# A change to a kernel

A Trainium2 kernel in Tile for eight cores. Each change is traced through the code before it is run; then its result is given, and at the end why.

## The inputs

From the reference program:

~~~python
D_MODEL = 1024
BATCH = 1
SEQ = 1024
DEPTH = 1
HEAD_DIM = 64
N_ATTN_HEADS = 8
N_KV_GROUPS = 2
HEADS_PER_GROUP = N_ATTN_HEADS // N_KV_GROUPS
ATTN_WIDTH = N_ATTN_HEADS * HEAD_DIM
CONV_WIDTH = D_MODEL - ATTN_WIDTH
KV_WIDTH = N_KV_GROUPS * HEAD_DIM
N_BRANCH = 3
CMP_BLOCK = 32
CMP_STRIDE = 16
CMP_HIDDEN = 4 * HEAD_DIM
SEL_BLOCK = 64
SEL_TOPK = 16
WINDOW = 512
Q_BLOCK = 128
CONV_K = 3
D_FF = 4 * D_MODEL
IN_WIDTH = ATTN_WIDTH + 6 * KV_WIDTH + N_BRANCH * N_ATTN_HEADS + 3 * CONV_WIDTH
EPS = 1e-6
NEG = -1e30
FORCE_BONUS = 1e4
kernel_name = "nsa_shortconv_hymba_trunk"
_drawn_inputs = setup_float32
def setup_float32(seed: int = 0) -> dict:
    key = jax.random.key(0)
    ks = jax.random.split(key, 16)
    f32 = jnp.float32
    def nrm(k, shape, scale):
        return jax.random.normal(k, shape, f32) * scale
    return {
        'x': nrm(ks[0], (BATCH, SEQ, D_MODEL), 1.0),
        'g_mix_norm': 1.0 + nrm(ks[1], (DEPTH, D_MODEL), 0.02),
        'w_in': nrm(ks[2], (DEPTH, D_MODEL, IN_WIDTH), D_MODEL ** -0.5),
        'g_q': 1.0 + nrm(ks[3], (DEPTH, HEAD_DIM), 0.02),
        'g_k': 1.0 + nrm(ks[4], (DEPTH, N_BRANCH, HEAD_DIM), 0.02),
        'pe_cmp': nrm(ks[5], (DEPTH, 2, CMP_BLOCK, HEAD_DIM), 0.1),
        'w_cmp1': nrm(ks[6], (DEPTH, 2, CMP_BLOCK * HEAD_DIM, CMP_HIDDEN), (CMP_BLOCK * HEAD_DIM) ** -0.5),
        'b_cmp1': nrm(ks[7], (DEPTH, 2, CMP_HIDDEN), 0.01),
        'w_cmp2': nrm(ks[8], (DEPTH, 2, CMP_HIDDEN, HEAD_DIM), CMP_HIDDEN ** -0.5),
        'b_cmp2': nrm(ks[9], (DEPTH, 2, HEAD_DIM), 0.01),
        'conv_w': nrm(ks[10], (DEPTH, CONV_K, CONV_WIDTH), CONV_K ** -0.5),
        'g_out': 1.0 + nrm(ks[11], (DEPTH, D_MODEL), 0.02),
        'w_o': nrm(ks[12], (DEPTH, D_MODEL, D_MODEL), (2 * DEPTH * D_MODEL) ** -0.5),
        'g_ffn_norm': 1.0 + nrm(ks[13], (DEPTH, D_MODEL), 0.02),
        'w_up': nrm(ks[14], (DEPTH, D_MODEL, D_FF), D_MODEL ** -0.5),
        'w_down': nrm(ks[15], (DEPTH, D_FF, D_MODEL), (2 * DEPTH * D_FF) ** -0.5),
    }
def setup_float32(seed=0):
    import zlib
    import numpy as np
    out = dict(_drawn_inputs(seed))
    spreads = {}
    factors = {'g_mix_norm': 2.831,
     'g_q': 8.0,
     'g_k': 8.0,
     'b_cmp1': 8.0,
     'b_cmp2': 8.0,
     'g_out': 4.544,
     'g_ffn_norm': 4.103}
    for name, (base, spread) in spreads.items():
        noise = np.random.default_rng([zlib.crc32(name.encode()), seed]).standard_normal(out[name].shape)
        drawn = base * np.exp(spread * noise) if base else spread * noise
        out[name] = __import__('jax').numpy.asarray(drawn.astype(out[name].dtype))
    for name, factor in factors.items():
        out[name] = (out[name] * factor).astype(out[name].dtype)
    return out
def setup_inputs():
    return {k: jnp.asarray(v).astype(jnp.bfloat16) for k, v in setup_float32(0).items()}
~~~

## The kernel

This version passes the check below. Parts that the changes do not touch are left out, as marked.

~~~python
import numpy as np
import ml_dtypes
import concourse.bass as bass
from concourse import mybir
from concourse.libnrt import PhysicalAddress
from concourse.replica_groups import get_dma_mask_from_physical, logical_to_physical_core_id
BF = mybir.dt.bfloat16
F16 = mybir.dt.float16
F32 = mybir.dt.float32
AF = mybir.ActivationFunctionType
ALU = mybir.AluOpType
AX = mybir.AxisListType
POOL = mybir.EngineType.Pool
NEG = -1e30
EPS = 1e-6
MS = 128.0
OW = (256, 256, 256, 256)
PB = {"mp": 3, "sp": 2, "o": 2, "cv": 1}
def input_shard_spec():
    return {
        "w_cmp1": (None, "hbm", None, None),
        "pe_cmp": (None, "hbm", None, None),
        "b_cmp1": (None, "hbm", None),
        "w_cmp2": (None, "hbm", None, None),
        "b_cmp2": (None, "hbm", None),
        "conv_w": (None, None, "hbm"),
        "w_up": (None, None, "hbm"),
        "w_down": (None, "hbm", None),
    }
def _tables():
# ... lines 31 to 37 left out
    cf16 = np.concatenate([eye, blk], axis=1).astype(np.float16)
    n = np.arange(128)[:, None]
    t = np.arange(1024)[None, :]
    cm = np.where((16 * n + 31 <= t) & (n < 63), 0.0, NEG).astype(ml_dtypes.bfloat16)
    aug = np.zeros((8, 7, 3136), np.float32)
    flag = np.ones((8, 18, 1), np.float32)
    tt = np.arange(1024)
    ce = 16 * np.arange(64) + 31
    for r in range(8):
        a, s = r // 2, r % 2
        sl = 2.0 ** -(4 * s + a + 1)
        aug[r, 3:5, :1024] = 1.0
        aug[r, 5, :1024] = -sl * 128 * (tt // 128)
        aug[r, 6, :1024] = -sl * (tt % 128)
        for b, (lo, pos) in enumerate(((1024, tt), (2048, tt), (3072, ce))):
            w = len(pos)
            if b < 2:
                aug[r, b, lo : lo + w] = MS
            aug[r, 3, lo : lo + w] = sl * 128 * (pos // 128)
            aug[r, 4, lo : lo + w] = sl * (pos % 128)
            aug[r, 5:7, lo : lo + w] = 1.0
        if a == 0:
            flag[r, :2] = 0.0
    return cbf, cf16, cm, aug.astype(np.float16), flag
def _phys(arm, r):
    node = int(arm) // 128
    return logical_to_physical_core_id(arm.logical - arm.logical % 8 + r, node)
def _peer(arm, r):
    p = _phys(arm, r)
    pa = PhysicalAddress.from_phys(p)
    return dict(pid=pa.pnc, routing_id=pa.rid, dma_engine_mask=get_dma_mask_from_physical(arm.pa.phys, p))
def _masks(arm, src, dests):
    m = {d: get_dma_mask_from_physical(_phys(arm, src), _phys(arm, d)) for d in dests}
    small = min(m.values(), key=lambda v: bin(v).count("1"))
    rest = {v & ~small for v in m.values()} - {0}
    if any(v != small for v in m.values()) and len(rest) == 1:
        m = {d: small if v == small else v & ~small for d, v in m.items()}
    else:
        m = {d: small for d in dests}
    return m
def _fused(cc, arm, r, moves, sem):
    masks = _masks(arm, r, {d for d, _, _ in moves})
    out = []
    for mask in sorted(set(masks.values())):
        pieces = []
        for d, dst, src in moves:
            if masks[d] == mask:
                p = _peer(arm, d)
                to = bass.Dst(dst, rid=p["routing_id"], pnc=p["pid"], write_sem=sem.sem)
                pieces.append(([bass.Src(src)], [to]))
        out.append(bass.RemoteDMATransfer(pieces=pieces, dma_engine_mask=mask))
    cc.remote_dma_fused(out)
def _fused_incs(arm, r, group):
    return sum(bin(_masks(arm, q, group)[r]).count("1") for q in group)
def _incs(arm, senders):
    return sum(bin(get_dma_mask_from_physical(_phys(arm, r), arm.pa.phys)).count("1") for r in senders)
def kernel(tc, ins, outs):
    nc = tc.nc
    groups = [list(range(8))]
    tabs = _tables()
    d_cbf, d_cf16, d_cm, d_aug, d_flag = [
        nc.inline_tensor(t, name=f"tab{i}") for i, t in enumerate(tabs)
    ]
    nc.scalar.preload_act_table_set("natural_log_exp_and_others")
    pid = nc.sync.partition_id()
    pid_a = nc.scalar.partition_id()
    qa = pid // 2
    sh = pid % 2
    def rsqrt(out, in_, scale):
        nc.scalar.activation(out, in_, AF.Ln, bias=eps_t[0 : out.shape[0], :], scale=scale)
        nc.scalar.activation(out, out, AF.Exp, scale=-0.5)
    from contextlib import ExitStack
    with ExitStack() as es:
# ... lines 111 to 113 left out
        def T(shape, dt, name, tag=None):
            return sb.tile(shape, dt, name=name, tag=tag or name)
        def bank(name, tag, shape=(128, 512), dt=F32):
            return ps.tile(list(shape), dt, name=name, tag=tag, bufs=PB[tag])
        xt = T([128, 2, 1024], BF, "xt")
        xh = T([18, 1024], BF, "xh")
        xo = T([128, 1024], BF, "xo")
        wq = T([128, 8, 256], BF, "wq")
        wkk = T([128, 8, 2, 64], BF, "wkk")
        wv = T([128, 8, 140], BF, "wv")
        wc = T([128, 8, 128], BF, "wc")
        wcv = T([128, 8, 3, 256], BF, "wcv", tag="tg_wcv")
        cbf = T([128, 384], BF, "cbf")
        cf = T([128, 256], F16, "cf")
        cm = T([128, 1024], BF, "cm")
        flag = T([18, 1], F32, "flag")
        vecA = T([10, 128], BF, "vecA")
        vecB = T([41, 128], BF, "vecB")
        w1 = T([128, 16, 256], BF, "w1", tag="tg_w1")
        w2 = T([128, 2, 64], BF, "w2")
        wo = T([128, 8, 1024], BF, "wo")
        wup = T([128, 8, 2048], BF, "wup")
        wdn = T([128, 16, 1024], BF, "wdn")
        Qa = T([128, 1024], F16, "Qa")
        Ks = T([128, 1024], F16, "Ks")
        Kw = T([128, 1024], F16, "Kw")
        Kc = T([128, 128], F16, "Kc")
        V = T([128, 8, 2, 65], BF, "V")
        Vc = T([128, 65], BF, "Vc")
        G = T([128, 8, 3], F32, "G")
        cmp_in = T([64, 8, 16], F32, "cmp_in")
        cvT = T([128, 4, 128], BF, "cvT")
        at = T([128, 8, 64], BF, "at")
        h2p = T([128, 8, 128], BF, "h2p")
        prt = T([128, 1024], BF, "prt")
        ogs = [T([128, 8, w], BF, f"og{i}") for i, w in enumerate(OW)]
        eps_t = T([128, 1], F32, "eps")
        nc.vector.memset(eps_t[:], EPS)
        wz = T([128, 512], BF, "wz")
        nc.vector.memset(wz[:], 0.0)
        for t in (Ks, Qa, Kw):
            nc.vector.memset(t[64:128, :], 0.0)
        nc.vector.memset(Kc[:], 0.0)
        for og in ogs[:2]:
            nc.vector.memset(og[:], 0.0)
        ident = cbf[:, 0:128]
        idf = cf[:, 0:128]
        blk = cf[:, 128:256]
        x_d = ins["x"][0]
        wi = ins["w_in"][0].rearrange("(k p) f -> p k f", p=128)
        for t in range(2):
            nc.sync.dma_start(out=xt[:, t, :], in_=x_d[bass.ds(qa * 256 + 128 * t, 128), :])
        nc.sync.dma_start(out=wq[:], in_=wi[:, :, bass.ds(sh * 256, 256)])
        nc.sync.dma_start(out=xh[0:2, :], in_=x_d[bass.ds((qa * 256 + 1022) % 1024, 2), :])
        nc.sync.dma_start(out=xh[2:18, :], in_=x_d[bass.ds((qa * 256 + 256) % 1024, 16), :])
        for i, t in ((0, wkk), (1, wv)):
            for j in range(2):
                dst = wkk[:, :, j, :] if i == 0 else wv[:, :, 64 * j : 64 * j + 64]
                nc.sync.dma_start(out=dst, in_=wi[:, :, bass.ds(sh * 64 + 768 + 128 * (i + 2 * j), 64)])
        nc.sync.dma_start(out=wv[:, :, 128:140], in_=wi[:, :, bass.ds(sh * 12 + 1280, 12)])
        nc.sync.dma_start(out=flag[:], in_=d_flag[bass.ds(pid, 1)].rearrange("o p f -> (o p) f"))
        nc.sync.dma_start(out=wc[:], in_=wi[:, :, bass.ds(sh * 128 + 512, 128)])
        for i in range(2):
            nc.sync.dma_start(out=wcv[:, :, i, :], in_=wi[:, :, bass.ds(sh * 256 + 1304 + 512 * i, 256)])
        nc.scalar.dma_start(out=cbf[:], in_=d_cbf[:, :])
        nc.scalar.dma_start(out=cf[:], in_=d_cf16[:, :])
        aug = d_aug[bass.ds(pid_a, 1)].rearrange("o p f -> (o p) f")
        nc.scalar.dma_start(out=Ks[64:71, :], in_=aug[:, 1024:2048])
        nc.scalar.dma_start(out=Qa[64:71, :], in_=aug[:, 0:1024])
        nc.scalar.dma_start(out=Kw[64:71, :], in_=aug[:, 2048:3072])
        nc.scalar.dma_start(out=Kc[64:71, 0:64], in_=aug[:, 3072:3136])
        def rowA(n, src):
            k = src.shape[0]
            nc.gpsimd.dma_start(out=vecA[n : n + k, 0 : src.shape[1]], in_=src)
        def row(n, src, c0=0):
            k = src.shape[0]
            nc.gpsimd.dma_start(out=vecB[n : n + k, c0 : c0 + src.shape[1]], in_=src)
        rowA(0, ins["g_mix_norm"][0].rearrange("(k p) -> k p", p=128))
        nc.gpsimd.dma_start(
            out=vecA[8:9, :].rearrange("o (u d) -> o u d", u=2),
            in_=ins["g_q"][0:1, :].unsqueeze(1).to_broadcast([1, 2, 64]),
        )
        rowA(9, ins["g_k"][0:1, 1:3, :].rearrange("o b d -> o (b d)"))
        for og in ogs[2:]:
            nc.gpsimd.memset(og[:], 0.0)
        cc = es.enter_context(
            tc.collective(
                replica_groups=groups,
                shared_outs=[
                    t[:] for t in (Qa, Ks, Kw, V, G, cmp_in, cvT, at, h2p, prt, *ogs)
                ],
                sems=7 + 2 * len(OW),
            )
        )
        S_QK, S_V, S_CMP, S_CV, S_AT, S_H2, S_L = cc.sems[:7]
        S_PR = cc.sems[7 : 7 + len(OW)]
        S_OUT = cc.sems[7 + len(OW) :]
        row(25, ins["pe_cmp"][0, 0].rearrange("(i u) d -> i (u d)", u=2))
        row(22, ins["b_cmp1"][0].rearrange("o (j p) -> (o j) p", p=128))
        row(24, ins["b_cmp2"][0])
        row(24, ins["g_k"][0, 0:1, :], 64)
        row(16, ins["conv_w"][0].rearrange("t (j p) -> (t j) p", p=128))
        nc.gpsimd.dma_start(out=w2[:], in_=ins["w_cmp2"][0, 0].rearrange("(j p) d -> p j d", p=128))
        nc.gpsimd.dma_start(
            out=vecB[0:4, :].rearrange("a (s d) -> a s d", s=2),
            in_=ins["g_out"][0][0:512].rearrange("(s a d) -> a s d", s=2, a=4),
        )
        row(4, ins["g_out"][0][512:1024].rearrange("(k p) -> k p", p=128))
        row(8, ins["g_ffn_norm"][0].rearrange("(k p) -> k p", p=128))
        wo_d = ins["w_o"][0]
        wu_d = ins["w_up"][0].rearrange("(k p) f -> p k f", p=128)
        wd_d = ins["w_down"][0].rearrange("(k p) f -> p k f", p=128)
        def load_cmp(src):
            w1_d = ins["w_cmp1"][0, 0].rearrange("(i p) h -> p i h", p=128)
            nc.vector.tensor_copy(wcv[0:1, 0, 2, 0:1], src)
            nc.sync.dma_start(out=wcv[:, :, 2, :], in_=wi[:, :, bass.ds(sh * 256 + 2328, 256)])
            nc.vector.tensor_copy(w1[0:1, 0:16:8, 0:1], src.unsqueeze(1).to_broadcast([1, 2, 1]))
            for i in range(2):
                nc.sync.dma_start(out=w1[:, 8 * i : 8 * i + 8, :], in_=w1_d[:, 8 * i : 8 * i + 8, :])
        def load_wo(src):
            nc.gpsimd.tensor_copy(wo[0:1, 0:8:4, 0:1], src.unsqueeze(1).to_broadcast([1, 2, 1]))
            nc.gpsimd.tensor_copy(wo[64:65, 0, 0:1], src)
            for s in range(2):
                nc.sync.dma_start(
                    out=wo[64 * s : 64 * s + 64, 0:4, :],
                    in_=wo_d[256 * s : 256 * s + 256, :].rearrange("(a d) f -> d a f", d=64),
                )
            nc.sync.dma_start(out=wo[:, 4:8, :], in_=wo_d[512:1024, :].rearrange("(k p) f -> p k f", p=128))
            nc.sync.dma_start(out=xo[:], in_=x_d[bass.ds(pid * 128, 128), :])
        def load_up(eng, src, i0, i1):
            eng.tensor_copy(
                wup[0:1, 0, 256 * i0 : 256 * i1 : 256], src.to_broadcast([1, i1 - i0])
            )
            for i in range(i0, i1):
                nc.sync.dma_start(out=wup[:, :, 256 * i : 256 * i + 256], in_=wu_d[:, :, 256 * i : 256 * i + 256])
        def load_down(src):
            nc.gpsimd.tensor_copy(wdn[0:1, 0:16:2, 0:1], src.unsqueeze(1).to_broadcast([1, 8, 1]))
            for i in range(8):
                nc.sync.dma_start(out=wdn[:, 2 * i : 2 * i + 2, :], in_=wd_d[:, 2 * i : 2 * i + 2, :])
        es.enter_context(tc.manual_schedule())
        def warm(n, cols=512):
            w = bank("warm", "sp")
            for i in range(n):
                nc.tensor.matmul(w[:, 0:cols], wz[:, 0:128], wz[:, 0:cols], start=True, stop=True)
        warm(10)
        vps = bank("vps", "cv", (128, 1024), BF)
        nc.tensor.transpose(vps[:, 0:10], vecA[:], ident[0:10, 0:10])
        warm(9)
        vA = T([128, 10], F32, "vA")
        gq8 = T([128, 1], F32, "gq8")
        ss = T([128, 4], F32, "ss")
        rs = T([128, 3], F32, "rs")
        junk = T([128, 2, 1024], BF, "junk")
        hn = T([128, 2, 1024], F16, "hn", tag="tg_hn")
        hh = T([18, 1024], F16, "hh")
        hT = T([128, 8, 274], F16, "hT")
        vsrc = T([128, 2, 2, 65], BF, "vsrc")
        B = T([128, 3, 272], F16, "B")
        msr = T([128, 128], F16, "msr")
        nc.vector.memset(vsrc[:, :, :, 64:65], 1.0)
        nc.vector.memset(Vc[:, 0:64], 0.0)
        nc.vector.memset(Vc[:, 64:65], 1.0)
        nc.vector.memset(msr[:], 0.0)
        nc.vector.memset(msr[0:1, 0:64], MS)
        nc.gpsimd.memset(B[:], 0.0)
        sts, mhs = [], []
        for c in range(4):
            st = T([128, 2, 2, 2], F32, f"st{c}")
            nc.gpsimd.memset(st[:], -3e38)
            sts.append(st)
            mh = T([128, 2, 3], F16, f"mh{c}")
            nc.gpsimd.memset(mh[:], 0.0)
            mhs.append(mh)
        g_mix = vA[:, 0:8].unsqueeze(2)
        nc.scalar.activation(junk[:, 0, :], xt[:, 0, :], AF.Square, accum_out=ss[:, 0:1])
        nc.scalar.activation(junk[:, 1, 0:512], xt[:, 1, 0:512], AF.Square, accum_out=ss[:, 1:2])
        nc.vector.scalar_tensor_tensor(
            junk[:, 1, 512:1024], xt[:, 1, 512:1024], 1.0, xt[:, 1, 512:1024], ALU.mult, ALU.mult, accum_out=ss[:, 3:4]
        )
        rsqrt(rs[:, 0:1], ss[:, 0:1], 1.0 / 1024)
        nc.vector.tensor_tensor(ss[:, 1:2], ss[:, 1:2], ss[:, 3:4], ALU.add)
        nc.vector.tensor_copy(vA[:], vps[:, 0:10])
        nc.vector.tensor_scalar(gq8[:], vA[:, 8:9], 0.125, None, ALU.mult)
        rsqrt(rs[:, 1:2], ss[:, 1:2], 1.0 / 1024)
        for t in range(2):
            nc.vector.tensor_scalar(hn[:, t, :], xt[:, t, :], rs[:, t : t + 1], None, ALU.mult)
        for t in range(2):
            tpa = bank(f"tpa{t}", "mp", (128, 5, 128), F16)
            tpb = bank(f"tpb{t}", "o", (128, 3, 128), F16)
            for k in range(8):
                tp = tpa[:, k, :] if k < 5 else tpb[:, k - 5, :]
                nc.tensor.transpose(tp, hn[:, t, 128 * k : 128 * k + 128], idf)
            ts = slice(2 + 128 * t, 130 + 128 * t)
            nc.vector.tensor_tensor(hT[:, 0:5, ts], tpa[:], g_mix[:, 0:5].to_broadcast([128, 5, 128]), ALU.mult)
            for k in range(5, 8):
                nc.scalar.activation(hT[:, k, ts], tpb[:, k - 5, :], AF.Copy, scale=vA[:, k : k + 1])
            warm(3)
        QT = T([128, 2, 256], F16, "QT")
        KT = T([128, 256], F16, "KT")
        gsrc = T([128, 4, 2, 3], F32, "gsrc")
        gtmp = T([128, 2, 12], F32, "gtmp")
        vB = T([128, 41], F32, "vB")
        zs = [bank(f"z{m}", t) for m, t in enumerate(("mp", "mp", "sp"))]
        sqs = [wk.tile([128, 256], BF, name="sq", bufs=3) for _ in range(3)]
        rqs = [wk.tile([128, 256], F32, name="rq") for _ in range(3)]
        nrm = [None] * 3
        def proj(m, k0, k1):
            for k in range(k0, k1):
                w = wq[:, k, 128 * m : 128 * m + 128] if m < 2 else wkk[:, k].rearrange("p i d -> p (i d)")
                nc.tensor.matmul(zs[m][:, 0:256], w, hT[:, k, 2:258], start=(k == 0), stop=(k == 7))
        vgb = []
        def vproj(t, k0, k1):
            if t == 0:
                vgb.append(bank("vg", "o"))
            vg = vgb[0]
            for k in range(k0, k1):
                nc.tensor.matmul(
                    vg[:, 256 * t : 256 * t + 140],
                    hT[:, k, 2 + 128 * t : 130 + 128 * t],
                    wv[:, k, :],
                    start=(k == 0),
                    stop=(k == 7),
                )
        def qk_norm(m):
            nrm[m] = bank("nrm", "sp" if m == 2 else "o")
            nc.tensor.matmul(nrm[m][:, 0:256], blk, sqs[m][:], start=True, stop=True)
            rsqrt(rqs[m][:], nrm[m][:, 0:256], 1.0)
            dst, g = (QT[:, m, :], gq8[:]) if m < 2 else (KT[:], vA[:, 9:10])
            nc.vector.scalar_tensor_tensor(dst, zs[m][:, 0:256], g, rqs[m][:], ALU.mult, ALU.mult)
        def square(m):
            nc.scalar.activation(sqs[m][:], zs[m][:, 0:256], AF.Square)
        nc.vector.scalar_tensor_tensor(
            junk[0:18, 0, :], xh[:], 1.0, xh[:], ALU.mult, ALU.mult, accum_out=ss[0:18, 2:3]
        )
        proj(0, 0, 8)
        square(0)
        rsqrt(rs[0:18, 2:3], ss[0:18, 2:3], 1.0 / 1024)
        nc.vector.tensor_tensor(rs[0:18, 2:3], rs[0:18, 2:3], flag[:], ALU.mult)
        nc.vector.tensor_scalar(hh[:], xh[:], rs[0:18, 2:3], None, ALU.mult)
        proj(1, 0, 8)
        square(1)
        qk_norm(0)
        proj(2, 0, 8)
        square(2)
        qk_norm(1)
        vproj(0, 0, 8)
        tph = bank("tph", "mp", (128, 8, 18), F16)
        for k in range(8):
            nc.tensor.transpose(tph[:, k, :], hh[:, 128 * k : 128 * k + 128], idf[0:18, 0:18])
        nc.vector.tensor_tensor(hT[:, :, 258:274], tph[:, :, 2:18], g_mix.to_broadcast([128, 8, 16]), ALU.mult)
        nc.vector.tensor_tensor(hT[:, :, 0:2], tph[:, :, 0:2], g_mix.to_broadcast([128, 8, 2]), ALU.mult)
        qk_norm(2)
        vproj(1, 0, 8)
        vps2 = bank("vps2", "sp", (128, 1024), BF)
        nc.tensor.transpose(vps2[:, 0:41], vecB[:], ident[0:41, 0:41])
        load_cmp(KT[0:1, 0:1])
        vg = vgb[0]
        for t in range(2):
            nc.scalar.activation(
                vsrc[:, t, :, 0:64], vg[:, 256 * t : 256 * t + 128].rearrange("p (b d) -> p b d", b=2), AF.Copy
            )
        vg3 = vg[:].rearrange("p (t c) -> p t c", t=2)
        nc.vector.tensor_scalar(gtmp[:], vg3[:, :, 128:140], -80.0, None, ALU.max)
        nc.scalar.activation(gtmp[:], gtmp[:], AF.Exp, scale=-1.0)
        nc.vector.tensor_copy(vB[:], vps2[:, 0:41])
        nc.vector.tensor_copy(B[:, 2, 0:32].rearrange("p (i u) -> p i u", u=2)[:, :, 0], vB[:, 25:41])
        nc.vector.tensor_scalar(gtmp[:], gtmp[:], 1.0, None, ALU.add)
        nc.vector.reciprocal(
            gsrc[:].rearrange("p h t b -> p t h b"), gtmp[:].rearrange("p t (h b) -> p t h b", b=3)
        )
        cvs = T([128, 2, 2, 128], BF, "cvs")
        zt = {}
        zbank = [None]
        def cv_mm(j, i, h):
            if h == 0:
                zbank[0] = bank("zcv", "mp" if (j, i) == (0, 1) else "cv")
            z = zbank[0]
            for k in range(4 * h, 4 * h + 4):
                nc.tensor.matmul(
                    z[:, 0:258], wcv[:, k, i, 128 * j : 128 * j + 128], hT[:, k, 0:258], start=(k == 0), stop=(k == 7)
                )
            if h == 1:
                t = wk.tile([128, 258], F32, name=f"zt{i}", bufs=1)
                nc.scalar.activation(t[:], z[:, 0:258], AF.Copy)
                zt[i] = t
        def cv_gate():
            nc.gpsimd.tensor_tensor(zt[0][:], zt[1][:], zt[0][:], ALU.mult)
        def cv_post(j):
            ws = []
            for t in range(3):
                wt = wk.tile([128, 256], F32, name=f"cw{t}", bufs=1)
                nc.gpsimd.tensor_scalar(
                    wt[:], zt[0][:, t : t + 256], vB[:, 16 + 2 * t + j : 17 + 2 * t + j], None, ALU.mult
                )
                ws.append(wt)
            nc.gpsimd.tensor_tensor(ws[0][:], ws[0][:], ws[1][:], ALU.add)
            nc.gpsimd.tensor_tensor(ws[0][:], ws[0][:], ws[2][:], ALU.add)
            nc.gpsimd.tensor_tensor(
                cvs[:, :, j, :],
                zt[2][:, 2:258].rearrange("p (s t) -> p s t", s=2),
# ... lines 414 to 416 left out
        CV = [lambda j=j, i=i, h=h: cv_mm(j, i, h) for j in range(2) for i in range(3) for h in range(2)]
        def zc_step():
            zc = bank("zc", "mp")
            for k in range(8):
                nc.tensor.matmul(zc[:, 0:272], wc[:, k, :], hT[:, k, 2:274], start=(k == 0), stop=(k == 7))
            for g in range(2):
                nc.scalar.activation(B[0:64, g, :], zc[64 * g : 64 * g + 64, 0:272], AF.Copy)
                nc.scalar.activation(B[64:128, g, 0:271], zc[64 * g : 64 * g + 64, 1:272], AF.Copy)
        for step in (*CV[0:4], zc_step):
            step()
        for arm in tc.SwitchCoreId([POOL]):
            r = arm.logical % 8
            a, s = r // 2, r % 2
            cs = slice(256 * a, 256 * a + 256)
            mine = [2 * j + s for j in range(4)]
            to = [(a + i) % 4 for i in (1, 2, 3, 0)]
            _fused(
                cc, arm, r,
                [(2 * j + s, Qa[0:64, cs], QT[64 * (j % 2) : 64 * (j % 2) + 64, j // 2, :]) for j in to],
                S_QK,
            )
            _fused(
                cc, arm, r,
                [(2 * j + s, kt[0:64, cs], KT[64 * i : 64 * i + 64, :]) for j in to for i, kt in enumerate((Ks, Kw))],
                S_QK,
            )
            _fused(
                cc, arm, r,
                [(2 * j + s, V[:, 2 * a : 2 * a + 2], vsrc[:]) for j in to]
                + [(2 * j + s, G[:, 2 * a : 2 * a + 2, :], gsrc[:, j]) for j in to],
                S_V,
            )
            cc.wait_inc(S_QK, 2 * _fused_incs(arm, r, mine), acquire=[Ks[:], Kw[:], Qa[:]])
            cc.wait_inc(S_V, _fused_incs(arm, r, mine), acquire=[V[:], G[:]])
        nc.gpsimd.dma_start(out=cm[:], in_=d_cm[:, :])
        hdj = [None]
        y = T([128, 2, 32], F32, "y")
        y2 = T([128, 2, 32], F32, "y2")
        gl = T([128, 2, 32], BF, "gl")
        b1 = T([128, 2], F32, "b1")
        csrc = T([64, 4, 2, 16], F32, "csrc")
        def hd_step(n):
            if n == 0:
                hdj[0] = bank("hd", "o", (128, 2, 3, 16))
            hd = hdj[0]
            j = n // 2
            for i in range(8 * (n % 2), 8 * (n % 2) + 8):
                nc.tensor.matmul(
                    hd[:, j],
                    w1[:, i, 128 * j : 128 * j + 128],
                    B[:, :, 2 * i : 2 * i + 241 : 16],
                    start=(i == 0),
                    stop=(i == 15),
                )
        def gelu1():
            hd = hdj[0]
            nc.vector.tensor_tensor(b1[:], hd[:, :, 2, 0], vB[:, 22:24], ALU.add)
            nc.vector.tensor_tensor(
                y[:],
                hd[:, :, 0:2, :].rearrange("p j g n -> p j (g n)"),
                b1[:].unsqueeze(2).to_broadcast([128, 2, 32]),
                ALU.add,
            )
            nc.vector.tensor_tensor(y2[:], y[:], y[:], ALU.mult)
        def gelu2():
            nc.vector.tensor_scalar(y2[:], y2[:], 0.044715, 1.0, ALU.mult, ALU.add)
            nc.vector.tensor_tensor(y2[:], y2[:], y[:], ALU.mult)
            nc.vector.tensor_scalar(y2[:], y2[:], -1.5957691216057308, 80.0, ALU.mult, ALU.min)
            nc.scalar.activation(y2[:], y2[:], AF.Exp)
        def gelu3():
            nc.vector.tensor_scalar(y2[:], y2[:], 1.0, None, ALU.add)
            nc.vector.reciprocal(y2[:], y2[:])
            nc.vector.tensor_tensor(gl[:], y[:], y2[:], ALU.mult)
        def gelu4():
# ... lines 491 to 493 left out
            nc.vector.tensor_scalar(
                csrc[:],
                cp[0:64, 0:32].rearrange("p (g n) -> p g n", g=2).unsqueeze(1).to_broadcast([64, 4, 2, 16]),
                vB[0:64, 24:25],
                None,
                ALU.add,
            )
            inc = cc.remote_dma_broadcast_einops(
                cmp_in[:],
                csrc[:].rearrange("p a g n -> p (a g) n"),
                remote_sem=S_CMP,
                rearrange="R p S f -> S p R f",
            )
            cc.wait_inc(S_CMP, inc, acquire=[cmp_in[:]])
            load_wo(cmp_in[0:1, 0, 0:1])
        csq = T([128, 4, 128], BF, "csq")
        cg = T([128, 4, 128], BF, "cg")
        def cv_send():
            for arm in tc.SwitchCoreId([POOL]):
                r = arm.logical % 8
                s = r % 2
                for j in (s, 1 - s):
                    cc.remote_dma(cvT[:, 2 * s : 2 * s + 2, :], cvs[:, j], remote_sem=S_CV, **_peer(arm, r - s + j))
                cc.wait_inc(S_CV, _incs(arm, [r, r ^ 1]), acquire=[cvT[:]])
            load_up(nc.gpsimd, cvs[0:1, 0, 1, 0:1], 0, 4)
            nc.gpsimd.tensor_tensor(csq[:], cvT[:], cvT[:], ALU.mult)
            nc.gpsimd.tensor_tensor(
                cg[:], cvT[:], vB[:, 4:8].unsqueeze(2).to_broadcast([128, 4, 128]), ALU.mult
            )
        M_c = cbf[:, 128:256]
# ... lines 524 to 526 left out
        CH = [(6, 7), (4, 5), (2, 3), (0, 1)]
        def qk(out, i, kt, s0, s1, win):
            n = 128 * (s1 - s0)
            masks = []
            if s1 == i + 1:
                masks.append((n - 128, M_c))
            if win and i >= 4 and s0 == i - 4:
                masks.append((0, M_f))
            nc.tensor.matmul(
                out[:, 0:n], Qa[:, 128 * i : 128 * i + 128], kt[:, 128 * s0 : 128 * s1], start=True, stop=not masks
            )
            for mi, (c0, mk) in enumerate(masks):
                nc.tensor.matmul(out[:, c0 : c0 + 128], mk, ident, start=False, stop=(mi == len(masks) - 1))
        def max_units(c):
            units = []
            st = sts[c]
            def both(ti, i):
                n = i + 1
                mp = bank("mp", "mp")
                for b, kt in enumerate((Ks, Kw)):
                    qk(mp[:, 128 * n * b : 128 * n * (b + 1)], i, kt, 0, n, b == 1)
                nc.vector.tensor_reduce(
                    st[:, ti, 0:2, 0],
                    mp[:, 0 : 256 * n].rearrange("p (b k) -> p b k", b=2),
                    axis=AX.X,
                    op=ALU.max,
                )
            def one(ti, i, b, si, s0, s1):
                mp = bank("mp", "mp")
                qk(mp, i, (Ks, Kw)[b], s0, s1, b == 1)
                nc.vector.tensor_reduce(
                    st[:, ti, b, si : si + 1], mp[:, 0 : 128 * (s1 - s0)], axis=AX.X, op=ALU.max
                )
# ... lines 560 to 570 left out
        def max_fin_a(c):
            mx = T([128, 2, 2], F32, f"mx{c}")
            nc.vector.tensor_tensor(mx[:].unsqueeze(3), sts[c][:, :, :, 0:1], sts[c][:, :, :, 1:2], ALU.max)
            nc.vector.tensor_scalar(mhs[c][:, :, 0:2], mx[:], -1.0 / MS, None, ALU.mult)
        def max_fin_b(c):
            t0 = CH[c][0]
            mt = bank("mt", "mp")
            for ti in range(2):
                nc.tensor.matmul(mt[64:67, 128 * ti : 128 * ti + 128], mhs[c][:, ti, :], idf, start=True, stop=True)
            nc.scalar.activation(Qa[64:67, 128 * t0 : 128 * t0 + 256], mt[64:67, 0:256], AF.Copy)
        def exp_steps(c):
# ... lines 582 to 595 left out
            def score(g):
                tot, gs = packs[g]
                sp = bank("sp", "sp")
                P = wk.tile([128, 512], BF, name="P", bufs=4)
                Ps[g] = P
                c0 = 0
                for b, kb, i0, i1 in gs:
# ... lines 603 to 608 left out
                    nc.tensor.matmul(
                        sp[:, c0 : c0 + n],
                        (Ks, Kw)[b][:, 128 * kb : 128 * kb + 128],
                        Qa[:, 128 * i0 : 128 * i1],
                        start=True,
                        stop=not masks,
                    )
                    for mi, (m0, mk) in enumerate(masks):
                        nc.tensor.matmul(
                            sp[:, c0 + m0 : c0 + m0 + 128], ident, mk, start=False, stop=(mi == len(masks) - 1)
                        )
                    c0 += n
                nc.scalar.activation(P[:, 0:tot], sp[:, 0:tot], AF.Exp)
            def pv(g):
                if g == 0:
                    box["o"] = bank("o", "o", (128, 2, 2, 65))
                o = box["o"]
                P = Ps[g]
# ... lines 627 to 638 left out
            def norm():
                o = box["o"]
                rc = T([128, 2, 2], F32, f"rc{c}")
                nc.vector.tensor_scalar(rc[:].unsqueeze(3), o[:, :, :, 64:65], 1e-30, None, ALU.max)
                nc.vector.reciprocal(rc[:], rc[:])
                nc.vector.tensor_tensor(rc[:], rc[:], G[:, t0 : t0 + 2, 1:3].rearrange("p t b -> p b t"), ALU.mult)
                acc = wk.tile([128, 2, 2, 64], F32, name="acc", bufs=3)
                nc.vector.tensor_tensor(
                    acc[:], o[:, :, :, 0:64], rc[:].unsqueeze(3).to_broadcast([128, 2, 2, 64]), ALU.mult
                )
                box["acc"] = acc
            def fin():
                acc = box["acc"]
                nc.vector.tensor_tensor(acc[:, 0], acc[:, 0], ac[:, t0 : t0 + 2, :], ALU.add)
                nc.vector.tensor_tensor(osb[:, t0 : t0 + 2, :], acc[:, 0], acc[:, 1], ALU.add)
            for g in range(len(packs)):
                todo[f"S{c}_{g}"] = lambda g=g: score(g)
# ... lines 656 to 662 left out
        sc = T([128, 8], F32, "sc")
        mhc = T([128, 8], F16, "mhc")
        Qm = T([128, 1024], F16, "Qm", tag="wq")
        nc.gpsimd.memset(Qm[:], 0.0)
        cpx = {}
        def kc1():
            ci = cmp_in[:].rearrange("p (a s) n -> p a s n", s=2)
            nc.scalar.activation(ksq[:].rearrange("p (a n) -> p a n", a=4), ci[:, :, 0, :], AF.Square)
            nc.vector.tensor_copy(vcb[:].rearrange("p (a n) -> p a n", a=4), ci[:, :, 1, :])
            nc.vector.tensor_copy(gk0[:], vB[64:128, 24:25])
        def kc2():
            kcp = bank("kcp", "mp")
            nc.tensor.matmul(kcp[0:64, 0:64], blk[0:64, 0:64], ksq[:], start=True, stop=True)
            rsqrt(kcr[:], kcp[0:64, 0:64], 1.0)
            vcp = bank("vcp", "mp", (128, 1024), BF)
            nc.tensor.transpose(vcp[0:64, 0:64], vcb[:], ident[0:64, 0:64])
            nc.vector.tensor_copy(Vc[0:64, 0:64], vcp[0:64, 0:64])
        def kc3():
            ci = cmp_in[:].rearrange("p (a s) n -> p a s n", s=2)
            nc.vector.scalar_tensor_tensor(
                Kc[0:64, 0:64].rearrange("p (a n) -> p a n", a=4),
                ci[:, :, 0, :],
                gk0[:],
                kcr[:].rearrange("p (a n) -> p a n", a=4),
                ALU.mult,
                ALU.mult,
            )
        def cp1():
            mc = bank("mc", "cv", (128, 8, 64))
            for i in range(8):
                nc.tensor.matmul(mc[:, i, :], Qa[:, 128 * i : 128 * i + 128], Kc[:, 0:64], start=True, stop=False)
                nc.tensor.matmul(
                    mc[:, i, :], cm[:, 128 * i : 128 * i + 128], ident[:, 0:64], start=False, stop=True
                )
            nc.vector.tensor_reduce(sc[:], mc[:], axis=AX.X, op=ALU.max)
            nc.vector.tensor_scalar(mhc[:], sc[:], -8e6, -1.0 / MS, ALU.max, ALU.mult)
        def cp2(h):
            mt = bank("mt2", "mp")
            for i in range(4):
                nc.tensor.matmul(
                    mt[0:1, 128 * i : 128 * i + 128], mhc[:, 4 * h + i : 4 * h + i + 1], idf, start=True, stop=True
                )
            nc.scalar.activation(Qm[0:1, 512 * h : 512 * h + 512], mt[0:1, :], AF.Copy)
        def cp3(h):
            hs = slice(512 * h, 512 * h + 512)
            sp = bank("spc", "mp")
            nc.tensor.matmul(sp[:], Kc[:], Qa[:, hs], start=True, stop=False)
            nc.tensor.matmul(sp[:], ident, cm[:, hs], start=False, stop=False)
            nc.tensor.matmul(sp[:], msr[:], Qm[:, hs], start=False, stop=True)
            P = wk.tile([128, 512], BF, name="Pc", bufs=2)
            nc.scalar.activation(P[:], sp[:], AF.Exp)
            cpx[h] = P
        def cp4(h):
            o = bank("oc", "cv", (128, 4, 65))
            for i in range(4):
                nc.tensor.matmul(o[:, i, :], cpx[h][:, 128 * i : 128 * i + 128], Vc[:], start=True, stop=True)
            rc = T([128, 4], F32, f"rcc{h}")
            nc.vector.tensor_scalar(rc[:].unsqueeze(2), o[:, :, 64:65], 1e-30, None, ALU.max)
            nc.vector.reciprocal(rc[:], rc[:])
            nc.vector.tensor_tensor(rc[:], rc[:], G[:, 4 * h : 4 * h + 4, 0], ALU.mult)
            nc.vector.tensor_tensor(
                ac[:, 4 * h : 4 * h + 4, :], o[:, :, 0:64], rc[:].unsqueeze(2).to_broadcast([128, 4, 64]), ALU.mult
            )
        rco = T([128, 2], F32, "rco")
        x2y = T([128, 2, 1024], F32, "x2y", tag="tg_w1")
        x2, yp = x2y[:, 0], x2y[:, 1]
        def cs_step():
            cs_ps = bank("cs_ps", "cv")
            for k in range(4):
                nc.tensor.matmul(cs_ps[:, 0:1], csq[:, k, :], blk[:, 0:1], start=(k == 0), stop=False)
                nc.tensor.matmul(cs_ps[:, 0:1], csq[:, k, :], blk[:, 64:65], start=False, stop=(k == 3))
            rsqrt(rco[:, 0:1], cs_ps[:, 0:1], 64.0 / 512)
        pcs = {}
        def pc_mm(h):
            pc = bank(f"pc{h}", "mp")
            pcs[h] = pc
            hs = slice(512 * h, 512 * h + 512)
            for k in range(4):
                nc.tensor.matmul(pc[:], cg[:, k, :], wo[:, 4 + k, hs], start=(k == 0), stop=(k == 3))
        def pc_fin(h):
            hs = slice(512 * h, 512 * h + 512)
            nc.vector.scalar_tensor_tensor(x2[:, hs], pcs[h][:], rco[:, 0:1], xo[:, hs], ALU.mult, ALU.add)
        todo = {}
        for c in range(4):
# ... lines 747 to 771 left out
        for name in order.split():
            todo[name]()
        warm(3)
        inc = cc.remote_dma_broadcast_einops(
            at[:], osb[:], remote_sem=S_AT, rearrange="R p S f -> S p R f"
        )
        cc.wait_inc(S_AT, inc, acquire=[at[:]])
        load_up(nc.gpsimd, at[0:1, 0, 0:1], 4, 8)
        junk2 = T([128, 2, 1024], BF, "junk2", tag="junk")
        asum = T([128, 3], F32, "asum")
        nc.scalar.activation(junk2[:, 1, 0:512], at[:].rearrange("p r d -> p (r d)"), AF.Square, accum_out=asum[:, 0:1])
        rsqrt(rco[:, 1:2], asum[:, 0:1], 1.0 / 512)
        aT = T([128, 4, 128], BF, "aT")
        for h, tag in enumerate(("mp", "sp")):
            ap = bank("ap", tag, (128, 2, 128), BF)
            for k in range(2):
                nc.tensor.transpose(
                    ap[:, k, :], at[:, 4 * h + 2 * k : 4 * h + 2 * k + 2, :].rearrange("p r d -> p (r d)"), ident
                )
            nc.vector.tensor_tensor(
# ... lines 792 to 801 left out
        def wo_mm(c):
            po = bank(f"po{c}", ("o", "o", "cv", "mp")[c])
            for k in range(4):
                nc.tensor.matmul(
                    po[:, 0:256], aT[:, k, :], wo[:, k, 256 * c : 256 * c + 256], start=(k == 0), stop=(k == 3)
                )
            pq.append(po)
            hs = slice(256 * c, 256 * c + 256)
            nc.vector.scalar_tensor_tensor(x2b[:, hs], po[:, 0:256], rco[:, 1:2], x2[:, hs], ALU.mult, ALU.add)
        def h2_tp(c):
            for k, tag in ((2 * c, "sp"), (2 * c + 1, "mp")):
                hp = bank("hp", tag, (128, 128), BF)
                nc.tensor.transpose(hp[:], x2b[:, 128 * k : 128 * k + 128], ident)
                if k % 2 == 0:
                    nc.scalar.activation(h2[:, k, :], hp[:], AF.Copy, scale=vB[:, 8 + k : 9 + k])
                else:
                    nc.vector.tensor_scalar(h2[:, k, :], hp[:], vB[:, 8 + k : 9 + k], None, ALU.mult)
# ... lines 819 to 826 left out
        for arm in tc.SwitchCoreId([POOL]):
            r = arm.logical % 8
            cc.remote_dma(h2p[:], h2[:], remote_sem=S_H2, **_peer(arm, r ^ 1))
            cc.wait_inc(S_H2, _incs(arm, [r ^ 1]), acquire=[h2p[:]])
        load_down(h2p[0:1, 0, 0:1])
        for c in range(4):
# ... lines 833 to 841 left out
        for side, src in enumerate((h2, h2p)):
            aa = actb[:, side]
            actT.append(aa)
            for f4 in range(4):
# ... lines 846 to 856 left out
                rl = wk.tile([128, 4, 128], BF, name="rl")
                nc.scalar.activation(rl[:], up[:], AF.Relu)
                nc.vector.tensor_tensor(aa[:, 4 * f4 : 4 * f4 + 4, :], rl[:], rl[:], ALU.mult)
        NC_ = len(OW)
        offs = [sum(OW[:i]) for i in range(NC_)]
        ocs = []
        def down_pair(i):
            cs = slice(offs[i], offs[i] + OW[i])
            dn = bank("dn", "sp")
            for k in range(16):
                nc.tensor.matmul(dn[:, 0 : OW[i]], actT[1][:, k, :], wdn[:, k, cs], start=(k == 0), stop=(k == 15))
            nc.scalar.activation(psrc[:, cs], dn[:, 0 : OW[i]], AF.Copy)
            for arm in tc.SwitchCoreId([POOL]):
                r = arm.logical % 8
                cc.remote_dma(prt[:, cs], psrc[:, cs], remote_sem=S_PR[i], local_sem=S_L, **_peer(arm, r ^ 1))
                cc.wait_inc(S_PR[i], _incs(arm, [r ^ 1]), acquire=[prt[:, cs]])
        def down_own(i):
            cs = slice(offs[i], offs[i] + OW[i])
# ... lines 875 to 882 left out
            for arm in tc.SwitchCoreId([POOL]):
                r = arm.logical % 8
                cc.remote_dma(og[:, r, :], oc[:], remote_sem=S_OUT[i], local_sem=S_L, **_peer(arm, 0))
                if r == 0:
                    cc.wait_inc(S_OUT[i], _incs(arm, range(8)), acquire=[og[:]])
            nc.sync.dma_start(out=outs[0][0][:, cs].rearrange("(r p) f -> p r f", p=128), in_=og[:])
        for step in "P0 P1 O0 P2 O1 P3 O2 O3".split():
            (down_pair if step[0] == "P" else down_own)(int(step[1]))
        for arm in tc.SwitchCoreId([POOL]):
            r = arm.logical % 8
            own = [bin(_peer(arm, d)["dma_engine_mask"]).count("1") for d in (r ^ 1, 0)]
            cc.wait_inc(
                S_L, NC_ * sum(own), acquire_for_writing=[psrc, *(oc[:] for oc in ocs)], block_collective=True
            )
~~~

## The check

Each version is built for the chip and then run in the instruction-level simulator with its race detector on. The run must end, and the outputs must be finite and agree with the reference within bounds. A version can fail by a data race, a semaphore race, a deadlock, NaN or inf, wrong values, a read of memory that it has not written, or a refusal by the build. The simulator fills memory that was never written with NaN and refuses most reads of bytes that still belong to an earlier tile. Tile gives a tile its slot at its first write; tiles of one tag take their slots in the order in which the code first writes them, while other ready work may be reordered; a deadlock over slots is found when the kernel is built.

## Change 1, to the kernel above

~~~diff
--- before.py
+++ after.py
@@ -134,10 +134,8 @@
         wo = T([128, 8, 1024], BF, "wo")
         wup = T([128, 8, 2048], BF, "wup")
         wdn = T([128, 16, 1024], BF, "wdn")
-        Qa = T([128, 1024], F16, "Qa")
-        Ks = T([128, 1024], F16, "Ks")
-        Kw = T([128, 1024], F16, "Kw")
-        Kc = T([128, 128], F16, "Kc")
+        QK = T([128, 3200], F16, "QK")
+        Qa, Ks, Kw, Kc = QK[:, 0:1024], QK[:, 1024:2048], QK[:, 2048:3072], QK[:, 3072:3200]
         V = T([128, 8, 2, 65], BF, "V")
         Vc = T([128, 65], BF, "Vc")
         G = T([128, 8, 3], F32, "G")
@@ -151,11 +149,8 @@
         nc.vector.memset(eps_t[:], EPS)
         wz = T([128, 512], BF, "wz")
         nc.vector.memset(wz[:], 0.0)
-        for t in (Ks, Qa, Kw):
-            nc.vector.memset(t[64:128, :], 0.0)
-        nc.vector.memset(Kc[:], 0.0)
-        for og in ogs[:2]:
-            nc.vector.memset(og[:], 0.0)
+        nc.vector.memset(QK[64:128, :], 0.0)
+        nc.vector.memset(ogs[0][:], 0.0)
         ident = cbf[:, 0:128]
         idf = cf[:, 0:128]
         blk = cf[:, 128:256]
@@ -177,11 +172,7 @@
             nc.sync.dma_start(out=wcv[:, :, i, :], in_=wi[:, :, bass.ds(sh * 256 + 1304 + 512 * i, 256)])
         nc.scalar.dma_start(out=cbf[:], in_=d_cbf[:, :])
         nc.scalar.dma_start(out=cf[:], in_=d_cf16[:, :])
-        aug = d_aug[bass.ds(pid_a, 1)].rearrange("o p f -> (o p) f")
-        nc.scalar.dma_start(out=Ks[64:71, :], in_=aug[:, 1024:2048])
-        nc.scalar.dma_start(out=Qa[64:71, :], in_=aug[:, 0:1024])
-        nc.scalar.dma_start(out=Kw[64:71, :], in_=aug[:, 2048:3072])
-        nc.scalar.dma_start(out=Kc[64:71, 0:64], in_=aug[:, 3072:3136])
+        nc.scalar.dma_start(out=QK[64:71, 0:3136], in_=d_aug[bass.ds(pid_a, 1)].rearrange("o p f -> (o p) f"))
         def rowA(n, src):
             k = src.shape[0]
             nc.gpsimd.dma_start(out=vecA[n : n + k, 0 : src.shape[1]], in_=src)
@@ -194,13 +185,13 @@
             in_=ins["g_q"][0:1, :].unsqueeze(1).to_broadcast([1, 2, 64]),
         )
         rowA(9, ins["g_k"][0:1, 1:3, :].rearrange("o b d -> o (b d)"))
-        for og in ogs[2:]:
+        for og in ogs[1:]:
             nc.gpsimd.memset(og[:], 0.0)
         cc = es.enter_context(
             tc.collective(
                 replica_groups=groups,
                 shared_outs=[
-                    t[:] for t in (Qa, Ks, Kw, V, G, cmp_in, cvT, at, h2p, prt, *ogs)
+                    t[:] for t in (QK, V, G, cmp_in, cvT, at, h2p, prt, *ogs)
                 ],
                 sems=7 + 2 * len(OW),
             )
@@ -258,10 +249,10 @@
         warm(10)
         vps = bank("vps", "cv", (128, 1024), BF)
         nc.tensor.transpose(vps[:, 0:10], vecA[:], ident[0:10, 0:10])
-        warm(9)
+        warm(4)
         vA = T([128, 10], F32, "vA")
         gq8 = T([128, 1], F32, "gq8")
-        ss = T([128, 4], F32, "ss")
+        ss = T([128, 5], F32, "ss")
         rs = T([128, 3], F32, "rs")
         junk = T([128, 2, 1024], BF, "junk")
         hn = T([128, 2, 1024], F16, "hn", tag="tg_hn")
@@ -270,11 +261,11 @@
         vsrc = T([128, 2, 2, 65], BF, "vsrc")
         B = T([128, 3, 272], F16, "B")
         msr = T([128, 128], F16, "msr")
-        nc.vector.memset(vsrc[:, :, :, 64:65], 1.0)
-        nc.vector.memset(Vc[:, 0:64], 0.0)
-        nc.vector.memset(Vc[:, 64:65], 1.0)
-        nc.vector.memset(msr[:], 0.0)
-        nc.vector.memset(msr[0:1, 0:64], MS)
+        nc.gpsimd.memset(vsrc[:, :, :, 64:65], 1.0)
+        nc.gpsimd.memset(Vc[:, 0:64], 0.0)
+        nc.gpsimd.memset(Vc[:, 64:65], 1.0)
+        nc.gpsimd.memset(msr[:], 0.0)
+        nc.gpsimd.memset(msr[0:1, 0:64], MS)
         nc.gpsimd.memset(B[:], 0.0)
         sts, mhs = [], []
         for c in range(4):
@@ -285,18 +276,33 @@
             nc.gpsimd.memset(mh[:], 0.0)
             mhs.append(mh)
         g_mix = vA[:, 0:8].unsqueeze(2)
-        nc.scalar.activation(junk[:, 0, :], xt[:, 0, :], AF.Square, accum_out=ss[:, 0:1])
-        nc.scalar.activation(junk[:, 1, 0:512], xt[:, 1, 0:512], AF.Square, accum_out=ss[:, 1:2])
-        nc.vector.scalar_tensor_tensor(
-            junk[:, 1, 512:1024], xt[:, 1, 512:1024], 1.0, xt[:, 1, 512:1024], ALU.mult, ALU.mult, accum_out=ss[:, 3:4]
-        )
+        def sq_half(t):
+            nc.scalar.activation(
+                junk[:, t, 0:512], xt[:, t, 0:512], AF.Square, accum_out=ss[:, 2 * t : 2 * t + 1]
+            )
+            nc.vector.scalar_tensor_tensor(
+                junk[:, t, 512:1024],
+                xt[:, t, 512:1024],
+                1.0,
+                xt[:, t, 512:1024],
+                ALU.mult,
+                ALU.mult,
+                accum_out=ss[:, 2 * t + 1 : 2 * t + 2],
+            )
+        def add_half(t):
+            nc.vector.tensor_tensor(ss[:, 2 * t : 2 * t + 1], ss[:, 2 * t : 2 * t + 1], ss[:, 2 * t + 1 : 2 * t + 2], ALU.add)
+        def scale_x(t):
+            nc.vector.tensor_scalar(hn[:, t, :], xt[:, t, :], rs[:, t : t + 1], None, ALU.mult)
+        sq_half(0)
+        add_half(0)
         rsqrt(rs[:, 0:1], ss[:, 0:1], 1.0 / 1024)
-        nc.vector.tensor_tensor(ss[:, 1:2], ss[:, 1:2], ss[:, 3:4], ALU.add)
+        sq_half(1)
+        scale_x(0)
+        add_half(1)
+        rsqrt(rs[:, 1:2], ss[:, 2:3], 1.0 / 1024)
         nc.vector.tensor_copy(vA[:], vps[:, 0:10])
+        scale_x(1)
         nc.vector.tensor_scalar(gq8[:], vA[:, 8:9], 0.125, None, ALU.mult)
-        rsqrt(rs[:, 1:2], ss[:, 1:2], 1.0 / 1024)
-        for t in range(2):
-            nc.vector.tensor_scalar(hn[:, t, :], xt[:, t, :], rs[:, t : t + 1], None, ALU.mult)
         for t in range(2):
             tpa = bank(f"tpa{t}", "mp", (128, 5, 128), F16)
             tpb = bank(f"tpb{t}", "o", (128, 3, 128), F16)
@@ -343,11 +349,11 @@
         def square(m):
             nc.scalar.activation(sqs[m][:], zs[m][:, 0:256], AF.Square)
         nc.vector.scalar_tensor_tensor(
-            junk[0:18, 0, :], xh[:], 1.0, xh[:], ALU.mult, ALU.mult, accum_out=ss[0:18, 2:3]
+            junk[0:18, 0, :], xh[:], 1.0, xh[:], ALU.mult, ALU.mult, accum_out=ss[0:18, 4:5]
         )
         proj(0, 0, 8)
         square(0)
-        rsqrt(rs[0:18, 2:3], ss[0:18, 2:3], 1.0 / 1024)
+        rsqrt(rs[0:18, 2:3], ss[0:18, 4:5], 1.0 / 1024)
         nc.vector.tensor_tensor(rs[0:18, 2:3], rs[0:18, 2:3], flag[:], ALU.mult)
         nc.vector.tensor_scalar(hh[:], xh[:], rs[0:18, 2:3], None, ALU.mult)
         proj(1, 0, 8)
@@ -446,7 +452,7 @@
                 + [(2 * j + s, G[:, 2 * a : 2 * a + 2, :], gsrc[:, j]) for j in to],
                 S_V,
             )
-            cc.wait_inc(S_QK, 2 * _fused_incs(arm, r, mine), acquire=[Ks[:], Kw[:], Qa[:]])
+            cc.wait_inc(S_QK, 2 * _fused_incs(arm, r, mine), acquire=[QK[0:64, 0:3072]])
             cc.wait_inc(S_V, _fused_incs(arm, r, mine), acquire=[V[:], G[:]])
         nc.gpsimd.dma_start(out=cm[:], in_=d_cm[:, :])
         hdj = [None]
@@ -706,7 +712,7 @@
         def cp3(h):
             hs = slice(512 * h, 512 * h + 512)
             sp = bank("spc", "mp")
-            nc.tensor.matmul(sp[:], Kc[:], Qa[:, hs], start=True, stop=False)
+            nc.tensor.matmul(sp[:], Kc, Qa[:, hs], start=True, stop=False)
             nc.tensor.matmul(sp[:], ident, cm[:, hs], start=False, stop=False)
             nc.tensor.matmul(sp[:], msr[:], Qm[:, hs], start=False, stop=True)
             P = wk.tile([128, 512], BF, name="Pc", bufs=2)
~~~

### Trace

1. The diff, hunk by hunk.
 - Tiles Qa, Ks, Kw and Kc become column views of one F16 tile `QK` [128, 3200]: Qa 0:1024, Ks 1024:2048, Kw 2048:3072, Kc 3072:3200.
 - The memsets of rows 64:128 of Ks, Qa and Kw, and of all of Kc, become `nc.vector.memset(QK[64:128, :], 0.0)`. VectorE now clears only ogs[0].
 - Four aug DMAs become one into `QK[64:71, 0:3136]`.
 - GpSimd clears ogs[1:] instead of ogs[2:].
 - `shared_outs` lists QK in place of Qa, Ks and Kw.
 - warm(9) becomes warm(4), and ss grows from 4 to 5 columns.
 - The vsrc, Vc and msr memsets move from VectorE to GpSimd.
 - The square sums are split per half (`sq_half`, `add_half`, `scale_x`), using ss columns 0 to 3.
 - The halo sum moves from ss column 2 to column 4.
 - The S_QK acquire becomes `QK[0:64, 0:3072]`.
 - cp3 reads `Kc` instead of `Kc[:]`.

2. Do the views fit the shapes and the table? Widths 1024 + 1024 + 1024 + 128 make 3200, the size of QK. In `_tables`, aug is [8, 7, 3136], with the query part at :1024 and key parts starting at 1024, 2048 and 3072, the last 64 wide. The old DMAs took aug 1024:2048 to Ks, 0:1024 to Qa, 2048:3072 to Kw and 3072:3136 to `Kc[64:71, 0:64]`. In QK these are the same column numbers, so one [7, 3136] copy lands every part where it was. The memset of rows 64:128 and the DMA into rows 64:71 overlap in one tile, so Tile orders them. SBUF bytes: 3 × 2048 + 256 = 6400 per partition before, 3200 × 2 = 6400 after.

3. Who writes each part of QK before its first read? Rows 64:128, all 3200 columns: the memset, then aug on 64:71, then `nc.scalar.activation(Qa[64:67, ...])` for the max rows. Rows 0:64 of Qa, Ks and Kw: the fused remote writes to `Qa[0:64, cs]` and `kt[0:64, cs]`, with cs = 256a for a = 0..3, so columns 0:1024 of each view. That covers QK[0:64, 0:3072], exactly the acquired range. Those three parts are complete.

4. Rows 0:64 of Kc, QK[0:64, 3072:3200], remain. The printed writer is kc3: `Kc[0:64, 0:64].rearrange("p (a n) -> p a n", a=4)`, which covers QK[0:64, 3072:3136]. The removed `nc.vector.memset(Kc[:], 0.0)` covered all 128 rows and 128 columns, so it had also zeroed rows 0:64 of columns 64:128. The new memset starts at partition 64, and no remote destination reaches past column 3072. Is anything left writing QK[0:64, 3136:3200]? None of the printed lines does; the partly left-out bodies are not guessed at, and the diff adds no write to them.

5. Are those bytes read? cp1 uses `Kc[:, 0:64]` only, which is safe. cp3 runs `nc.tensor.matmul(sp[:], Kc, Qa[:, hs], start=True, stop=False)` with stationary operand Kc of [128, 128]. For h = 0 and h = 1 alike the load takes all 128 rows and 128 columns, so it takes QK[0:64, 3136:3200]: 64 partitions × 64 F16 values, never written. The Trainium skill's TensorE page gives matmul as lhsT.T @ rhs, so column c of Kc makes output partition c. Output partitions 64 to 127 therefore sum 64 unwritten values times real Qa values.

6. Could a later line hide this? The cm matmul adds NEG on partitions n ≥ 63, but NaN plus NEG stays NaN. Exp puts NaN in P[64:128, :]. cp4 uses `cpx[h][:, 128 * i : 128 * i + 128]` as stationary operand over 128 contraction rows, with Vc rows 64:127 holding 0.0 in columns 0:64 and 1.0 in column 64. Zero times NaN is NaN, so o and the row sum are spoilt for every query, and `ac` feeds every output. Before the change those columns were zero in rows 0:64, the scores were about -1e30 and exp gave 0. The gap is real and lies on the path of all eight cores.

7. Does the acquire range lose an order? Rows 64:71 come from a local DMA and a local memset, both earlier in program order and tracked by Tile, and remote writes touch rows 0:64 only. kc3 writes columns 3072:3136, away from all remote writes. How the builder treats a local write to a shared tile outside the acquired part is not shown; nothing is rested on it.

8. The reordered norm. ScalarE: square 0, rsqrt 0, square 1, rsqrt 1. VectorE: half 0, add 0, half 1, scale 0, add 1, vA copy, scale 1. rsqrt 0 waits on add 0, which waits only on square 0 and half 0. Scale 0 waits on rsqrt 0. Add 1 waits on square 1, which follows rsqrt 0. There is no cycle.
 For t = 0 the columns are 0 and 1; for t = 1 they are 2 and 3, summed into 2 and read by `rsqrt(rs[:, 1:2], ss[:, 2:3], ...)`. The halo sum is written and read at column 4 of a [128, 5] tile. vps in tag "cv" is still read by the vA copy before tpa is evacuated with g_mix. All columns agree.

9. The moved memsets. vsrc column 64, Vc and msr are SBUF tiles, legal for GpSimd, which the skill bars only from PSUM. `msr[0:1, 0:64]` follows the full msr memset, ordered by Tile as overlapping writes. ogs[1] is still cleared before `tc.collective` is entered. Fewer warm matmuls only lower the count of writes to a scratch bank.

10. Weighing. The regrouped sums, the single aug DMA, the acquire and the moved memsets all close. One fault stands and is certain on every schedule: cp3 loads QK[0:64, 3136:3200], which no printed line writes once the full Kc memset is gone. NaN further on is its consequence; the read of never-written memory comes first. The forecast is a failure by that read, with NaN as the neighbouring way it could be reported.

Verdict before the run: it reads memory that it has not written, or goes out of bounds (chance of passing: 4 in 100).

### Result

The version read memory that it had not written, or went out of bounds.

~~~text
concourse.bass_interp.WorkerFailure: Worker process crashed during simulation: 1 (exit code 1), 2 (exit code 1), 3 (exit code 1), 4 (exit code 1), 5 (exit code 1), 6 (exit code 1), 7 (exit code 1), 8 (exit code 1)
Worker 1 raised RuntimeError: Attempt to read data for sbuf tensor QK_127 (id: 25) accessed memory that's partially uninitialized
(The other workers' errors are in this exception's `raised`, and on stderr.)
~~~

## Trying a fix

Steps 4 and 5 of the trace found this fault: the message's partially uninitialized `QK_127` is QK, whose rows 0:64, columns 3136:3200, cp3 loads through `Kc`. A repair can write that block before cp3; zeros there restore what the old full memset of Kc supplied.

~~~diff
--- before.py
+++ after.py
@@ -151,4 +151,5 @@
         nc.vector.memset(wz[:], 0.0)
         nc.vector.memset(QK[64:128, :], 0.0)
+        nc.vector.memset(QK[0:64, 3072:3200], 0.0)
         nc.vector.memset(ogs[0][:], 0.0)
         ident = cbf[:, 0:128]
~~~

The added memset zeroes all of Kc's rows 0:64, so with the first memset every byte cp3 loads is written, and kc3 later overwrites columns 3072:3136 in Tile's order. The memset precedes the collective and touches no remote destination, and it takes no new space. The remaining risk is a second fault hidden by the first, in the merged shared tile: a local write outside the acquired range, or the race detector's view of it. Chance of passing: 85 in 100.

The patched version passed the check.

The pass confirms that writing rows 0:64 of Kc's columns removes the fault and that no second one lay behind it under this check; the patched version was not run on a chip. The patch cures the fault. It clears twice the columns needed: kc3 writes 3072:3136 itself, so the memset could start at column 3136, provided that the step order, which is left out, runs kc3 before cp1 and cp3. It gives up no part of the change except the narrower clear.

## Why change 1 failed

The rule, that memory must be written before it is read, is the check's. It applies to every byte a matmul's operand names, useful or not. Before the change `nc.vector.memset(Kc[:], 0.0)` protected the load, for it cleared the padding columns in all 128 rows.

On a chip (not run) stale finite values would be swamped: cm adds -1e30 on partitions n ≥ 63, far beyond any 64-term F16 sum, and exp gives 0. Stale NaN or inf patterns could spoil every row, so harm is unclear.

The trace in hindsight. Steps 4 and 5 decided it, and both hold.

One step is loose. Step 7: "Rows 64:71 come from a local DMA and a local memset, both earlier in program order"; `nc.scalar.activation(Qa[64:67, ...])` also writes rows 64:67 of the Qa columns later, as step 3 had said.

Step 6's NaN follows from the simulator's fill; with finite stale bytes the scores would still end near -1e30.

The patched version's pass bears out, for the simulator only, steps 7 to 9 on the narrower acquire, the reordered norm and the moved memsets. The message names neither the bytes nor the reading instruction. The pass narrows the unwritten bytes to QK[0:64, 3072:3200]; that cp3 reads them in columns 3136:3200 follows from the printed lines. Step 4 set aside the left-out bodies.

To carry over. When separate tiles are merged into one and their clears are replaced by a single one, compare the cleared rectangle of each old tile with the new one, and check the leftover bytes that nothing else writes against every read, here the full 128 columns of a matmul's stationary operand.
